# A change to a kernel

A Trainium2 kernel in Tile for eight cores. Each change is traced through the code before it is run; then its result is given, and at the end why.

## The inputs

From the reference program:

~~~python
D_MODEL = 2048
BATCH = 1
SEQ = 256
DEPTH = 2
N_MIXERS = 2
N_LAYERS_A = (DEPTH + 1) // 2
N_LAYERS_B = DEPTH // 2
CHUNK = 128
SGU_WIDTH = D_MODEL
SGU_GROUP = 128
SGU_HEADS = SGU_WIDTH // SGU_GROUP
SSM_WIDTH = D_MODEL
SSM_GROUP = 16
SSM_HEADS = SSM_WIDTH // SSM_GROUP
SSM_STATE = 64
DT_MIN = 1e-3
DT_MAX = 1e-1
FFN_HIDDEN = 5632
CONV_WIDTH = 3
EPS = 1e-6
kernel_name = 'hybrid_sgu_s5_convffn'
_first_inputs = setup_float32
~~~

The reference program's inputs, by name, type and shape, before any split over the cores:

~~~text
x: bfloat16 [1, 256, 2048]
norm_mix_g: bfloat16 [2, 2048]
norm_ffn_g: bfloat16 [2, 2048]
a_w_in: bfloat16 [1, 2048, 4096]
a_g_v: bfloat16 [1, 2048]
a_w_s: bfloat16 [1, 16, 128, 128]
a_b_s: bfloat16 [1, 16, 128]
a_w_out: bfloat16 [1, 2048, 2048]
b_w_in: bfloat16 [1, 2048, 2048]
b_a_re: bfloat16 [1, 128, 64]
b_a_im: bfloat16 [1, 128, 64]
b_log_dt: bfloat16 [1, 128]
b_b_re: bfloat16 [1, 128, 64, 16]
b_b_im: bfloat16 [1, 128, 64, 16]
b_c_re: bfloat16 [1, 128, 16, 64]
b_c_im: bfloat16 [1, 128, 16, 64]
b_d: bfloat16 [1, 2048]
b_w_glu: bfloat16 [1, 2048, 4096]
f_w_up: bfloat16 [2, 2048, 11264]
f_conv_w: bfloat16 [2, 3, 11264]
f_conv_b: bfloat16 [2, 11264]
f_w_down: bfloat16 [2, 5632, 2048]
final_g: bfloat16 [2048]
~~~

## The kernel

This version passes the check below. Parts that the changes do not touch are left out, as marked.

~~~python
import math
from concourse import mybir
import concourse.bass as bass
from concourse.masks import make_identity
BF = mybir.dt.bfloat16
F16 = mybir.dt.float16
F32 = mybir.dt.float32
I32 = mybir.dt.int32
ALU = mybir.AluOpType
ACTF = mybir.ActivationFunctionType
AX = mybir.AxisListType
ET = mybir.EngineType
G8 = [list(range(8))]
EPS = 1e-6
ALLAX = ("core_a", "core_b", "hbm")
HID = 704
FH = 5632
SQD = math.sqrt(2048.0)
TINY = 1e-30
US_TOP = 32768.0
def input_shard_spec():
    return {
# ... lines 23 to 37 left out
def kernel(tc, ins, outs):
    nc = tc.nc
    out = outs[0]
    V, S, P, T = nc.vector, nc.scalar, nc.gpsimd, nc.tensor
# ... lines 42 to 46 left out
    ):
        def psm(shape, dt=F32, name="pm"):
            return pm.tile(shape, dt, name=name, tag="pm")
        def psd(shape, dt=F32, name="pd"):
            return pd.tile(shape, dt, name=name, tag="pd")
        def const(shape, dt, name):
            return cp.tile(shape, dt, name=name)
        def work(shape, dt, name, tag=None, bufs=2):
            return kp.tile(shape, dt, name=name, tag=tag or name, bufs=bufs)
        pid = nc.sync.partition_id()
        bufN = [const([128, 8, 2, 130], F16, f"bufN{h}") for h in range(4)]
        bufH = [[const([128, 8, 2, 128], BF, f"bufH{h}{s}") for s in range(3)] for h in range(2)]
        NST = 8
        gst = [const([128, 8, 1], F32, f"gst{i}") for i in range(NST)]
        gst2 = [const([128, 8, 2], F32, f"gsu{i}") for i in range(2)]
        shared = [*bufN, *bufH[0], *bufH[1], *gst, *gst2]
        plain = lambda b: b[:].rearrange("p r m t -> p (r m t)")[:, 0:2048]
        as_rmt = lambda a: a.rearrange("p (r m t) -> p r m t", r=8, m=2)
        usb = [as_rmt(plain(bufN[2 + h])) for h in range(2)]
        gyb = [as_rmt(plain(bufN[h]).bitcast(BF)) for h in range(2)]
        bufF = [plain(bufN[h]).bitcast(BF).rearrange("p (r f) -> p r f", r=8) for h in range(2)]
        idb = const([128, 128], BF, "idb")
        make_identity(nc, idb[:])
        idf = const([128, 128], F32, "idf")
        V.tensor_copy(idf[:], idb[:])
        idh = const([128, 128], F16, "idh")
        V.tensor_copy(idh[:], idb[:])
        onf = const([128, 128], F32, "onf")
        V.memset(onf[:], 1.0)
        gmd = const([128, 1], F32, "gmd")
        mhalf = const([128, 1], F32, "mhalf")
        V.memset(mhalf[:], -0.5)
        ebase = const([128, 1], F32, "ebase")
        V.memset(ebase[:], math.e)
        hm = [[const([128, 2, 128], BF, f"hm{h}{s}") for s in range(3)] for h in range(2)]
        for h in range(2):
            P.memset(hm[h][2][64:128, 1, :], 0.0)
        nmsg = [const([128, 2, 130], F16, f"nmsg{h}") for h in range(2)]
        P.memset(nmsg[0][:, :, 0:2], 0.0)
        hres = const([128, 2, 2, 128], F32, "hres")
        htok = const([128, 2, 257], F32, "htok")
        P.memset(htok[:, :, 256:257], math.sqrt(256 * EPS))
        wA = const([128, 16, 768], BF, "wA")
        up0 = const([128, 16, 512], BF, "up0")
# ... lines 91 to 93 left out
        def carver(flat):
            at = [0]
            def carve(shape, dt):
                n = math.prod(shape) * (2 if dt in (F32, I32) else 1)
                a = flat[:, at[0]:at[0] + n]
                at[0] += n
                assert at[0] <= flat.shape[1], at
                if dt != BF:
                    a = a.bitcast(dt)
                if len(shape) == 1:
                    return a
                names = "abcde"[:len(shape)]
                return a.rearrange(f"p ({' '.join(names)}) -> p {' '.join(names)}", **dict(zip(names, shape)))
# ... lines 107 to 110 left out
        def wload(dst, src, depth=4):
            i = nc.sync.dma_start(dst, src)
            if len(pend) >= depth:
                tc.add_manual_dep(i.ins, pend[-depth].ins.name, mybir.DependencyInfo(mybir.DependencyClass.Sync, mybir.DependencyReason.DATA), reason="paced weights")
            pend.append(i)
        kpc = lambda a: a.rearrange("(k p) c -> p k c", p=128)
        def load_up(l, depth, part=slice(0, 4)):
            wu = ins["f_w_up"]
            for dst, c0, n in ((up0[:, :, 0:256], 0, 256), (up0[:, :, 256:512], FH, 256), (upg, 256, 448), (upv, FH + 256, 448))[part]:
                ks = 4 if n == 256 else 2
                for k0 in range(0, 16, ks):
                    wload(dst[:, k0:k0 + ks, :], kpc(wu[l, 128 * k0:128 * (k0 + ks), bass.ds(pid * HID + c0, n)]), depth)
        def load_dn(l, depth):
            wd = ins["f_w_down"][l].rearrange("(r q) c -> q r c", r=8)
            for i in range(6):
                n = 128 if i < 5 else 64
                for r in range(0, 8, 4):
                    wload(dn[0:n, r:r + 4, i, :], wd[128 * i:128 * i + n, r:r + 4], depth)
# ... lines 129 to 159 left out
        gfo = const([128, 256], BF, "gfo")
        cwr = in_dn([768], BF)[0:16]
        fcw, fcb = ins["f_conv_w"], ins["f_conv_b"]
        for i, (nm, l) in enumerate((("norm_ffn_g", 0), ("norm_mix_g", 1), ("norm_ffn_g", 1))):
            nc.sync.dma_start(gr[2 * i:2 * i + 2, :], ins[nm][l, bass.ds(pid * 256, 256)].rearrange("(k p) -> k p", p=128))
        nc.sync.dma_start(cwr[0:12, 0:704], fcw[:].rearrange("l v (g c) -> (l v g) c", g=2)[:, bass.ds(pid * HID, 704)])
        nc.sync.dma_start(cwr[12:16, 0:704], fcb[:].rearrange("l (g c) -> (l g) c", g=2)[:, bass.ds(pid * HID, 704)])
        for ri, nm in enumerate(("re", "im")):
            nc.sync.dma_start(braw[:, ri], ins["b_b_" + nm][0].rearrange("(q e) p c -> (e p) q c", e=2))
# ... lines 169 to 176 left out
        ):
            nsem = [0]
            def allgather(dst, src, pat):
                sem = cc.sems[nsem[0]]
                nsem[0] += 1
                inc = cc.remote_dma_broadcast_einops(dst, src, remote_sem=sem, repeat=pat)
                cc.wait_inc(sem, inc, acquire=[dst])
            nst = [0]
            def gather_stat(st):
                g = gst[nst[0] % NST]
                nst[0] += 1
                allgather(g[:], st, "R p f -> S p R f")
                return g[:].rearrange("p r f -> p (r f)")
            def rsq(src, name):
                r = work([128, 1], F32, name)
                P.tensor_tensor(r[:], src, mhalf[:], op=ALU.pow)
                return r
            def bcast_cols(r, scale, pool=psd):
                dg = work([128, 128], F32, "dg", tag="m5", bufs=6)
                V.tensor_scalar(dg[:], idf[:], r, scale, op0=ALU.mult, op1=ALU.mult)
                ps = pool([128, 128], name="rb")
                T.matmul(ps[:], onf[:], dg[:], start=True, stop=True)
                return ps
            def warm(n):
                ps = psm([128, 4, 128], name="warm")
                for _ in range(n):
                    T.matmul(ps[:], idb[:], idb[:].unsqueeze(1).to_broadcast([128, 4, 128]), start=True, stop=True)
            warm(8)
            xT, xsc = [], []
            xss = [work([128, 2], F32, "xss") for h in range(2)]
            def x_r(h, s1):
                r = rsq(s1, "xrr")
                dgb = work([128, 128], BF, "xdg", tag="m5", bufs=6)
                V.tensor_scalar(dgb[:], idb[:], r[:], None, op0=ALU.mult)
                r16 = work([128, 1], BF, "xr16")
                V.tensor_copy(r16[:], r[:])
                return r, r16, dgb
            def x_sc(r, r16):
                rc = work([128, 1], F32, "xrc")
                V.reciprocal(rc[:], r16[:])
                V.tensor_scalar(rc[:], rc[:], r[:], gmx[:, 0:1], op0=ALU.mult, op1=ALU.mult)
                xsc.append(rc)
            def x_turn(h, dgb, mid=None):
                t = plain(bufH[h][0]).bitcast(F16).rearrange("p (k t) -> p k t", k=16)
                for q in range(4):
                    if q == 2 and mid:
                        mid()
                    ps = psd([128, 4, 128])
                    for i in range(4):
                        k = 4 * q + i
                        T.matmul(ps[:, i, :], xr[h][:, 128 * k:128 * k + 128], dgb[:], start=True, stop=True)
                    for i in range(1):
                        S.activation(t[:, 4 * q + i, :], ps[:, i, :], ACTF.Copy, scale=g16[:, 4 * q + i:4 * q + i + 1])
                    V.tensor_tensor(t[:, 4 * q + 1:4 * q + 4, :], ps[:, 1:4, :], g16[:, 4 * q + 1:4 * q + 4].unsqueeze(2).to_broadcast([128, 3, 128]), op=ALU.mult)
                xT.append(t)
# ... lines 232 to 235 left out
            s1 = work([128, 1], F32, "xs1")
            V.scalar_tensor_tensor(s1[:], xss[0][:, 0:1], EPS, xss[0][:, 1:2], op0=ALU.add, op1=ALU.add)
            S.activation(j1, xr[1], ACTF.Square, scale=1.0 / SQD, accum_out=xss[1][:, 0:1])
            ga64 = const([64, 1], F32, "ga64")
            V.tensor_reduce(ga64[:], gr4[:], op=ALU.max, axis=AX.X, apply_absolute_value=True)
            ps = psm([1, 64])
            T.transpose(ps[:], ga64[:], idf[0:64, 0:64])
            ps16 = psm([128, 16], BF)
            T.transpose(ps16[:], gr4[0:16, :], idb[0:16, 0:16])
            gm1 = const([1, 4], F32, "gm1")
            V.tensor_reduce(gm1[:], ps[:].rearrange("p (g k) -> p g k", k=16), op=ALU.max, axis=AX.X)
            V.tensor_scalar(gm1[:], gm1[:], TINY, None, op0=ALU.max)
            ps = psm([128, 4])
            T.matmul(ps[:], onf[0:1, :], gm1[:], start=True, stop=True)
            x0 = x_r(0, s1[:])
            s1 = work([128, 1], F32, "xs1")
            V.tensor_scalar(s1[:], xss[1][:, 0:1], EPS, None, op0=ALU.add)
            gmx = const([128, 8], F32, "gmx")
            V.tensor_copy(gmx[:, 0:4].rearrange("p (l n) -> p n l", l=2), ps[:].rearrange("p (n l) -> p n l", n=2))
            V.reciprocal(gmx[:, 4:8], gmx[:, 0:4])
            g16 = const([128, 16], F32, "g16")
            V.tensor_scalar(g16[:], ps16[:], gmx[:, 4:5], None, op0=ALU.mult)
            s5 = {}
            def s5_prep():
                xT5 = const([128, 2, 8, 2, 128], BF, "xT5")
                kk = const([128, 8, 2, 128], BF, "kk")
                in_kk = carver(kk[:].rearrange("p n t c -> p (n t c)"))
                af = in_dn([3, 128], F32)[0:8]
                V.tensor_copy(af[:, 0:2, :], a3[:])
                V.tensor_copy(af[:, 2, :].rearrange("q (e p) -> q e p", e=2), ldt[:].unsqueeze(2).to_broadcast([8, 2, 64]))
                ps = psm([128, 3, 8])
                for i in range(3):
                    T.transpose(ps[:, i, :], af[:, i, :], idf[0:8, 0:8])
                pr3 = const([128, 3, 8], F32, "pr3")
                V.tensor_copy(pr3[:], ps[:])
                lr, li = pr3[:, 0, :], pr3[:, 1, :]
                dt = const([128, 8], F32, "dt")
                P.tensor_tensor(dt[:], ebase[:].to_broadcast([128, 8]), pr3[:, 2, :], op=ALU.pow)
                yield "dt"
                mhp = const([128, 2], F32, "mhp")
                i4 = idf[:].rearrange("p (q e c) -> p q e c", e=2, c=16)
                for e in range(2):
                    V.tensor_reduce(mhp[:, e:e + 1], i4[:, :, e, :], op=ALU.add, axis=AX.XY)
                mpr = const([128, 4], F32, "mpr")
                V.tensor_reduce(mpr[:], idf[:].rearrange("p (q c) -> p q c", c=32), op=ALU.add, axis=AX.X)
                yield "mask"
                NM = 9 + 33
                mi32 = const([128, NM], I32, "mi32")
                P.iota(mi32[:, 0:9], pattern=[[1, 9]], base=0, channel_multiplier=0)
                P.iota(mi32[:, 9:NM], pattern=[[8, 33]], base=-8, channel_multiplier=0)
                mul = const([128, NM], F32, "mul")
                V.tensor_copy(mul[:], mi32[:])
                MAGIC = 12582912.0
                def frac(dst, src, tmp):
                    V.tensor_scalar(tmp, src, MAGIC, None, op0=ALU.add)
                    V.tensor_scalar(tmp, tmp, -MAGIC, None, op0=ALU.add)
                    V.tensor_tensor(dst, src, tmp, op=ALU.subtract)
                sm = lambda nm: const([128, 8], F32, nm)
                dl, f0, tp8 = sm("dl"), sm("f0"), sm("tp8")
                V.tensor_tensor(dl[:], dt[:], lr, op=ALU.mult)
                V.tensor_tensor(f0[:], dt[:], li, op=ALU.mult)
                yield "c"
                V.tensor_scalar(f0[:], f0[:], 1.0 / (2 * math.pi), None, op0=ALU.mult)
                yield "c"
                frac(f0[:], f0[:], tp8[:])
                yield "c"
                ang = const([128, 2, 8, NM], F32, "ang")
                tmpa = in_dn([2, 8, NM], F32)
                V.tensor_tensor(ang[:, 0], f0[:].unsqueeze(2).to_broadcast([128, 8, NM]), mul[:].unsqueeze(1).to_broadcast([128, 8, NM]), op=ALU.mult)
                yield "c"
                V.tensor_scalar(ang[:, 1], ang[:, 0], 0.25, None, op0=ALU.add)
                yield "c"
                frac(ang[:], ang[:], tmpa)
                yield "c"
                mag = const([128, 8, 9], F32, "mag")
                V.memset(mag[:, :, 0:1], 1.0)
                P.tensor_tensor(mag[:, :, 1], ebase[:].to_broadcast([128, 8]), dl[:], op=ALU.pow)
                for n in (1, 2, 4):
                    V.tensor_tensor(mag[:, :, n + 1:2 * n + 1], mag[:, :, 1:n + 1], mag[:, :, n:n + 1].to_broadcast([128, 8, n]), op=ALU.mult)
                yield "mag"
                S.activation(ang[:], ang[:], ACTF.Sin, scale=6.2831850)
                yield "sin"
                pw = const([128, 2, 8, 9], F32, "pw")
                V.tensor_tensor(pw[:, 0], mag[:], ang[:, 1, :, 0:9], op=ALU.mult)
                V.tensor_tensor(pw[:, 1], mag[:], ang[:, 0, :, 0:9], op=ALU.mult)
                pw16 = const([128, 2, 9, 8], F16, "pw16")
                V.tensor_copy(pw16[:].rearrange("p r n q -> p r q n"), pw[:])
                rotc = ang[:, 1, :, 9:NM]
                rneg = const([128, 8, 33], F32, "rneg")
                V.tensor_scalar(rneg[:], ang[:, 0, :, 9:NM], -1.0, None, op0=ALU.mult)
                rsn = (rneg[:], ang[:, 0, :, 9:NM])
                smul = const([128, 2, 8, 17], F32, "smul")
                V.memset(smul[:], 0.0)
                for ri in range(2):
                    V.tensor_copy(smul[:, ri, :, 1:17], mag[:, :, 8:9].to_broadcast([128, 8, 16]))
                yield "pw"
                den, am1, q1, q2, qr, qi = sm("den"), sm("am1"), sm("q1"), sm("q2"), sm("qr"), sm("qi")
                ai_ = pw[:, 1, :, 1]
                V.tensor_tensor(den[:], lr, lr, op=ALU.mult)
                V.tensor_tensor(q1[:], li, li, op=ALU.mult)
                V.tensor_tensor(den[:], den[:], q1[:], op=ALU.add)
                V.reciprocal(den[:], den[:])
                V.tensor_scalar(am1[:], pw[:, 0, :, 1], -1.0, None, op0=ALU.add)
                V.tensor_tensor(q1[:], am1[:], lr, op=ALU.mult)
                V.tensor_tensor(q2[:], ai_, li, op=ALU.mult)
                V.tensor_tensor(q1[:], q1[:], q2[:], op=ALU.add)
                V.tensor_tensor(qr[:], q1[:], den[:], op=ALU.mult)
                V.tensor_tensor(q1[:], ai_, lr, op=ALU.mult)
                V.tensor_tensor(q2[:], am1[:], li, op=ALU.mult)
                V.tensor_tensor(q1[:], q1[:], q2[:], op=ALU.subtract)
                V.tensor_tensor(qi[:], q1[:], den[:], op=ALU.mult)
                yield "q"
                bb = in_kk([2, 8, 16], F32)
                bt = in_kk([2, 8, 16], F32)
# ... lines 350 to 354 left out
                V.tensor_tensor(bt[:, 1], braw[:, 0], b3(qi[:]), op=ALU.mult)
                V.tensor_tensor(bb[:, 1], bt[:, 0], bt[:, 1], op=ALU.add)
                def normed(a, mh, nm):
                    mx = const([128, 1], F32, nm + "nrm")
                    V.tensor_reduce(mx[:], a.rearrange("p r q c -> p (r q c)"), op=ALU.max, axis=AX.X, apply_absolute_value=True)
                    V.tensor_scalar(mx[:], mx[:], TINY, None, op0=ALU.max)
                    ri_ = const([128, 1], F32, nm + "nrr")
                    V.reciprocal(ri_[:], mx[:])
                    a16 = in_kk([2, 16, 8], F16)
                    V.tensor_scalar(a16.rearrange("p r c q -> p r q c"), a, ri_[:], None, op0=ALU.mult)
                    m2 = const([128, 2, 2], F32, nm + "nm2")
                    V.tensor_scalar(m2[:, 0], mh, mx[:], None, op0=ALU.mult)
                    V.tensor_scalar(m2[:, 1], mh, mx[:], -1.0, op0=ALU.mult, op1=ALU.mult)
                    return a16, m2
# ... lines 369 to 386 left out
                tab = xT5[:].rearrange("p r n t c -> p (r n t c)").bitcast(F16).rearrange("p (r a n c q) -> p r a n c q", r=2, a=2, n=8, q=8)
                def power_apply(dst, src, p0, neg):
                    a16, m2 = src
                    bt4 = lambda a: a.unsqueeze(1).to_broadcast([128, 8, 16, 8])
# ... lines 391 to 426 left out
            prep = s5_prep()
            def step(n=1):
                for _ in range(n):
                    next(prep, None)
            def step_to(label):
                while next(prep, label) != label:
                    pass
            vt, ut, uvst = [], [], []
            sts = [work([128, 2], F32, "uvst") for h in range(2)]
            def uv_mm(h, c0):
                ps = psm([128, 256], name="psuv")
                for k in range(16):
                    T.matmul(ps[:], xT[h][:, k, :], wA[:, k, c0:c0 + 256], start=k == 0, stop=k == 15)
                return ps
            def u_part(h):
                ps = uv_mm(h, 0)
                u = in_dn([256], F32)
                S.activation(u[:], ps[:], ACTF.Gelu_apprx_tanh, scale=xsc[h][:])
                ut.append(u)
            def u_max(h):
                um = work([128, 1], F32, "um")
                V.tensor_reduce(um[:], ut[h][:], op=ALU.max, axis=AX.X, apply_absolute_value=True)
                V.tensor_scalar(sts[h][:, 1:2], um[:], sbd[:], TINY, op0=ALU.mult, op1=ALU.max)
            def v_part(h):
                v = in_dn([257], F32)
                P.memset(v[:, 256:257], math.sqrt(256 * EPS))
                ps = uv_mm(h, 256)
                S.activation(v[:, 0:256], ps[:], ACTF.Gelu_apprx_tanh, scale=xsc[h][:])
                vj = plain(bufH[1][1 + h]).bitcast(F32)[:, 0:257]
                S.activation(vj, v[:], ACTF.Square, scale=1.0 / SQD, accum_out=sts[h][:, 0:1])
                vt.append(v[:, 0:256])
            def uv_stat(h):
                allgather(gst2[h][:], sts[h][:], "R p f -> S p R f")
            finv = {}
            def spatial(h):
                rv = rsq(reduce1(nc, work, gst2[h][:, :, 0], ALU.add, "vs1"), "rv")
                bd = reduce1(nc, work, gst2[h][:, :, 1], ALU.max, "bd")
                f = work([128, 1], F32, "f")
                V.reciprocal(f[:], bd)
                vr = work([128, 256], F16, "vr", tag="m5", bufs=6)
                V.tensor_scalar(vr[:], vt[h], rv[:], None, op0=ALU.mult)
                V.tensor_scalar(ut[h][:], ut[h][:], f[:], US_TOP, op0=ALU.mult, op1=ALU.mult)
                ps = psm([128, 256], name="pss")
                for i in range(2):
                    T.matmul(ps[:, 128 * i:128 * i + 128], wsT[:, i, :], vr[:, 128 * i:128 * i + 128], start=True, stop=True)
                sg = work([128, 256], F32, "sg", tag="t1k", bufs=5)
                V.tensor_tensor(sg[:], ps[:], gvb[:], op=ALU.mult)
                us = work([128, 256], F16, "us", tag="m5", bufs=6)
                for i in range(2):
                    sl = slice(128 * i, 128 * i + 128)
                    V.scalar_tensor_tensor(us[:, sl], sg[:, sl], bsT[:, i:i + 1], ut[h][:, sl], op0=ALU.add, op1=ALU.mult)
                ps = psm([128, 2, 128], F16, name="pst")
                for i in range(2):
                    T.transpose(ps[:, i, :], us[:, 128 * i:128 * i + 128], idh[:])
                um = work([128, 2, 128], F16, "usm", tag="m5", bufs=6)
                S.copy(um[:], ps[:])
                allgather(usb[h], um[:], "R p m t -> S p R m t")
                ps = bcast_cols(bd, 1.0 / US_TOP)
                fi = in_dn([128], F32)
                S.copy(fi[:], ps[:])
                finv[h] = fi
            x1 = []
            x_turn(0, x0[2], lambda: x1.extend(x_r(1, s1[:])))
            x_sc(*x0[0:2])
            u_part(0)
            x_turn(1, x1[2])
            v_part(0)
            x_sc(*x1[0:2])
            gvm = const([128, 2], F32, "gvm")
            V.tensor_reduce(gvm[:], gvb[:].rearrange("p (h d) -> p h d", h=2), op=ALU.max, axis=AX.X, apply_absolute_value=True)
            wl1 = const([128, 2], F32, "wl1")
            V.tensor_reduce(wl1[:], wsr[:], op=ALU.add, axis=AX.X, apply_absolute_value=True)
            V.scalar_tensor_tensor(wl1[:], wl1[:], 46.0, gvm[:], op0=ALU.mult, op1=ALU.mult)
            ps = psm([128, 2], BF)
            T.transpose(ps[:], bsr[:], idb[0:2, 0:2])
            bsT = const([128, 2], F32, "bsT")
            V.tensor_copy(bsT[:], ps[:])
            bab = const([128, 2], F32, "bab")
            V.tensor_reduce(bab[:], bsT[:].unsqueeze(2), op=ALU.max, axis=AX.X, apply_absolute_value=True)
            V.tensor_tensor(wl1[:], wl1[:], bab[:], op=ALU.add)
            sbd = const([128, 1], F32, "sbd")
            V.tensor_reduce(sbd[:], wl1[:], op=ALU.max, axis=AX.X)
            u_max(0)
            uv_stat(0)
            step_to("dt")
            wsT = const([128, 2, 128], BF, "wsT")
            ps = psm([128, 2, 128], BF)
            for i in range(2):
                T.transpose(ps[:, i, :], wsr[:, i, :], idb[:])
            V.tensor_copy(wsT[:], ps[:])
            P.affine_select(out=wsT[:], in_=wsT[:], pattern=[[0, 2], [1, 128]], compare_op=ALU.is_ge, fill=0.0, base=0, channel_multiplier=-1)
            u_part(1)
            v_part(1)
            step_to("mag")
            u_max(1)
            uv_stat(1)
            step_to("sin")
            warm(2)
            spatial(0)
            for h in range(2):
                ps = psm([128, 2, 128], BF)
                for m in range(2):
                    T.transpose(ps[:, m, :], xsh[:, h, 128 * m:128 * m + 128], idb[:])
                V.tensor_copy(hres[:, h], ps[:])
            load_up(0, 3, slice(3, 4))
            warm(4)
            spatial(1)
            step_to("pw")
            ps = psm([128, 8], BF)
            T.transpose(ps[:], gr[:], idb[0:8, 0:8])
            gT = const([128, 8], F32, "gT")
            V.tensor_copy(gT[:], ps[:])
            for i in range(3):
                V.tensor_scalar(gT[:, 2 * i:2 * i + 2], gT[:, 2 * i:2 * i + 2], gmx[:, 5 + i:6 + i], None, op0=ALU.mult)
            stt, ghs, sqs, rr = {}, {}, {}, {}
            def pub_sq(h, gi):
                sq = work([128, 2, 128], F32, "sq", tag="t1k", bufs=5)
                S.activation(sq[:], hres[:, h], ACTF.Square)
                gh = work([128, 2, 128], F32, "gh")
                for m in range(2):
                    S.activation(gh[:, m, :], hres[:, h, m, :], ACTF.Copy, scale=gT[:, 2 * gi + m:2 * gi + m + 1])
                sqs[h], ghs[h] = sq, gh
            def pub_st(h):
                ps = psd([128, 1], name="pst")
                for m in range(2):
                    T.matmul(ps[:], sqs[h][:, m, :], onf[:, 0:1], start=m == 0, stop=m == 1)
                st = work([128, 1], F32, "hst")
                V.tensor_scalar(st[:], ps[:], 1.0 / 2048, EPS / 8, op0=ALU.mult, op1=ALU.add)
                stt[h] = gather_stat(st[:])
            def pub_r(h):
                rr[h] = rsq(reduce1(nc, work, stt[h], ALU.add, "hs1"), "hr")
            def pub_msg(h, dst):
                rb = bcast_cols(rr[h][:], 1.0)
                if h == 1:
                    V.tensor_copy(nmsg[1][:, :, 0:2], nmsg[0][:, :, 128:130])
                V.tensor_tensor(nmsg[h][:, :, 2:130], ghs[h][:], rb[:].unsqueeze(1).to_broadcast([128, 2, 128]), op=ALU.mult)
                allgather(dst[:], nmsg[h][:], "R p m t -> S p R m t")
            flat = lambda b: b[:].rearrange("p r m t -> p (r m) t")
            def a_out_mm(h):
                ps = psm([128, 2, 128])
                w = usb[h].rearrange("p r m t -> p (r m) t")
                for m in range(2):
                    for k in range(16):
                        T.matmul(ps[:, m, :], wA[:, k, 512 + 128 * m:640 + 128 * m], w[:, k, :], start=k == 0, stop=k == 15)
                return ps
            def a_out_resid(h, ps):
                tmp = work([128, 2, 128], F32, "tmp", tag="t1k", bufs=5)
                V.tensor_tensor(tmp[:], ps[:], finv[h].unsqueeze(1).to_broadcast([128, 2, 128]), op=ALU.mult)
                V.tensor_tensor(hres[:, h], hres[:, h], tmp[:], op=ALU.add)
            unfinished = []
            def up_flush():
                while unfinished:
                    unfinished.pop()()
            pups = {}
            def up_mm(l, h, i):
                hn = flat(bufN[h] if l == 0 else bufN[2 + h])
                if i < 5:
                    if i < 2:
                        wg, wv = up0[:, :, 128 * i:128 * i + 128], up0[:, :, 256 + 128 * i:384 + 128 * i]
                    else:
                        wg, wv = upg[:, :, 128 * i - 256:128 * i - 128], upv[:, :, 128 * i - 256:128 * i - 128]
                    ps = psm([128, 2, 130], name="pup")
                    for a, w in enumerate((wg, wv)):
                        for k in range(16):
                            T.matmul(ps[:, a, :], w[:, k, :], hn[:, k, :], start=k == 0, stop=k == 15)
                    zs = [(ps[:, a, :], cw[:, i, l, a, :]) for a in range(2)]
                else:
                    ps = psm([128, 130], name="pup")
                    for k in range(16):
                        T.matmul(ps[0:64, :], upg[:, k, 384:448], hn[:, k, :], start=k == 0, stop=k == 15)
                        T.matmul(ps[64:128, :], upv[:, k, 384:448], hn[:, k, :], start=k == 0, stop=k == 15)
                    zs = [(ps[:], cmx[:, l, :])]
                pups[h] = zs
            def up_post(l, h, i):
                zs = pups[h]
                accs = [work([128, 128], F32, "acc", bufs=6) for _ in zs]
                for acc, (z, c) in zip(accs, zs):
                    S.activation(acc[:], z[:, 2:130], ACTF.Identity, scale=c[:, 2:3], bias=c[:, 3:4])
                for k in (1, 0):
                    for acc, (z, c) in zip(accs, zs):
                        V.scalar_tensor_tensor(acc[:], z[:, k:k + 128], c[:, k:k + 1], acc[:], op0=ALU.mult, op1=ALU.add)
                th = work([128, 128], F32, "th", bufs=3)
                n = 128 if i < 5 else 64
                gate, tv = accs[0][0:n, :], th[0:n, :]
                S.activation(tv, gate, ACTF.Tanh, scale=0.5)
                up_flush()
                def finish():
                    if i < 5:
                        val = accs[1][:]
                    else:
                        vl = work([64, 128], F32, "vl")
                        V.tensor_copy(vl[:], accs[0][64:128, :])
                        val = vl[:]
                    V.scalar_tensor_tensor(tv, tv, 1.0, gate, op0=ALU.add, op1=ALU.mult)
                    V.tensor_tensor(hm[h][i // 2][0:n, i % 2, :], tv, val, op=ALU.mult)
                    if i % 2:
                        allgather(bufH[h][i // 2][:], hm[h][i // 2][:], "R p m t -> S p R m t")
                unfinished.append(finish)
                if i == 5:
                    up_flush()
            dps = {}
            def dn_T(h, s):
                if s == 0:
                    dps[h] = [psd([128, 128], name=f"pd{m}") for m in range(2)]
                for m in range(2):
                    for r in range(8):
                        for i in range(2):
                            T.matmul(dps[h][m][:], dn[:, r, 2 * s + i, 128 * m:128 * m + 128], bufH[h][s][:, r, i, :],
                                     start=s == 0 and r == 0 and i == 0, stop=s == 2 and r == 7 and i == 1)
            def dn_resid(h):
                for m in range(2):
                    V.tensor_tensor(hres[:, h, m, :], hres[:, h, m, :], dps[h][m][:], op=ALU.add)
            def dn_tok(h, s):
                if s == 0:
                    dps[h] = psd([128, 256], name="pdt")
                for r in range(8):
                    for i in range(2):
                        T.matmul(dps[h][:], bufH[h][s][:, r, i, :], dn[:, r, 2 * s + i, :],
                                 start=s == 0 and r == 0 and i == 0, stop=s == 2 and r == 7 and i == 1)
            def dn_tok_resid(h):
                V.tensor_tensor(htok[:, h, 0:256], htok[:, h, 0:256], dps[h][:], op=ALU.add)
            def s5_u(h):
                ps = psm([128, 2, 128])
                hT = flat(s5["src"][h])[:, :, 2:130]
                for t in range(2):
                    for k in range(16):
                        T.matmul(ps[:, t, :], wA[:, k, 128 * t:128 * t + 128], hT[:, k, :], start=k == 0, stop=k == 15)
                ub = work([128, 2, 16, 8], BF, "ub", tag="m5", bufs=6)
                S.activation(ub[:].rearrange("p t k j -> p t (k j)"), ps[:], ACTF.Copy, scale=gmx[:, 2:3])
                u32 = work([128, 2, 128], F32, "u32")
                S.activation(u32[:], ps[:], ACTF.Copy, scale=gmx[:, 2:3])
                s5[h] = (u32, ub)
            def s5_states(h):
                u32, ub = s5[h]
                sq = [(psd if q < 2 else psm)([128, 2, 2, 16], name=f"sq{q}") for q in range(4)]
                for t in range(2):
                    for ri in range(2):
                        for j in range(8):
                            for q in range(4):
                                rr = slice(32 * q, 32 * q + 32)
                                T.matmul(sq[q][:, ri, t, :], s5["xT5"][rr, ri, 7 - j, t, :], ub[rr, t, :, j], start=j == 0, stop=j == 7)
                yp = [psm([128, 16, 8], name=f"yp{t}") for t in range(2)]
                for t in range(2):
                    for n in range(8):
# ... lines 671 to 690 left out
            def s5_rot(h):
                u32, yp, t1, t2 = s5[h]
                gg = s5["g"]
                hb = work([128, 2, 8, 16], BF, "hb", tag="m5", bufs=6)
                c0 = 16 * h
                for ri in range(2):
                    V.tensor_tensor(t1[:, ri], gg[:, ri, :, 0:16], s5["rotc"][:, :, c0:c0 + 16], op=ALU.mult)
                    V.tensor_tensor(t2[:, ri], gg[:, ri, :, 0:16], s5["rsn"][ri][:, :, c0:c0 + 16], op=ALU.mult)
                for ri in range(2):
                    V.tensor_tensor(hb[:, ri], t1[:, ri], t2[:, 1 - ri], op=ALU.subtract)
                s5[h] = (u32, yp, hb)
            def s5_out(h):
# ... lines 703 to 709 left out
                for t in range(2):
                    V.scalar_tensor_tensor(y[:, t, :], u32[:, t, :], gT[:, 6 + t:7 + t], yp[t][:].rearrange("p k j -> p (k j)"), op0=ALU.mult, op1=ALU.add)
                gy = work([128, 2, 128], BF, "gy", tag="m5", bufs=6)
                S.activation(gy[:], y[:], ACTF.Gelu_apprx_tanh)
                allgather(gyb[h], gy[:], "R p m t -> S p R m t")
            def glu(h):
                yT = gyb[h].rearrange("p r m t -> p (r m) t")
                pg = [psm([128, 2, 128], name=f"pg{gv}") for gv in range(2)]
                for gv in (1, 0):
                    for m in range(2):
                        for k in range(16):
                            c = 256 + 256 * gv + 128 * m
                            T.matmul(pg[gv][:, m, :], wA[:, k, c:c + 128], yT[:, k, :], start=k == 0, stop=k == 15)
                s5["pg", h] = pg
            def glu_post(h):
                pg = s5["pg", h]
                th = work([128, 2, 128], F32, "gth", tag="t1k", bufs=5)
                S.activation(th[:], pg[1][:], ACTF.Tanh, scale=0.5)
                fm = lambda a: a.rearrange("p m t -> p (m t)")
                V.scalar_tensor_tensor(fm(th[:]), fm(th[:]), 1.0, fm(pg[0][:]), op0=ALU.add, op1=ALU.mult)
                V.scalar_tensor_tensor(fm(hres[:, h]), fm(th[:]), 0.5, fm(hres[:, h]), op0=ALU.mult, op1=ALU.add)
            def to_tok(h):
                ps = psd([128, 2, 128], name="ptk")
                for m in range(2):
                    T.transpose(ps[:, m, :], hres[:, h, m, :], idf[:])
                S.copy(htok[:, h, 0:256], ps[:].rearrange("p m t -> p (m t)"))
            def final_a(h):
                msg = work([128, 256], BF, "fmsg", tag="m5", bufs=6)
                V.tensor_tensor(msg[:], htok[:, h, 0:256], gfo[:], op=ALU.mult)
                st = work([128, 1], F32, "fst")
                fj = plain(bufH[0][0]).bitcast(F32)[:, 0:257]
                S.activation(fj, htok[:, h, :], ACTF.Square, scale=1.0 / SQD, accum_out=st[:])
                stt[h] = gather_stat(st[:])
                allgather(bufF[h], msg[:], "R p f -> S p R f")
            def final_b(h):
                r = rsq(reduce1(nc, work, stt[h], ALU.add, "fs1"), "fr")
                ot = s5["xT5"][:, h].rearrange("p n t c -> p (n t c)")
                hff = bufF[h].rearrange("p r f -> p (r f)")
                for q in range(2):
                    sl = slice(1024 * q, 1024 * q + 1024)
                    V.tensor_scalar(ot[:, sl], hff[:, sl], r[:], None, op0=ALU.mult)
                    nc.sync.dma_start(out[0, 128 * h:128 * h + 128, sl], ot[:, sl])
            warm(6)
            step_to("q")
            pa = [a_out_mm(0), a_out_mm(1)]
            a_out_resid(0, pa[0])
            pub_sq(0, 0)
            pub_st(0)
            a_out_resid(1, pa[1])
            pub_sq(1, 0)
            pub_st(1)
            step_to("bb")
            warm(6)
            pub_r(0)
            pub_msg(0, bufN[0])
            warm(3)
            pub_r(1)
            pub_msg(1, bufN[1])
            V.tensor_copy(cwr[:, 704:768], cwr[:, 640:704])
            ps = psm([128, 6, 16], BF)
            for i in range(6):
                T.transpose(ps[:, i, :], cwr[:, 128 * i:128 * i + 128], idb[0:16, 0:16])
            cw = const([128, 6, 2, 2, 4], F32, "cw")
            for l in range(2):
                V.tensor_copy(cw[:, :, l, :, 0:3], ps[:, :, 6 * l:6 * l + 6].rearrange("p i (v g) -> p i g v", g=2))
            V.tensor_copy(cw[:, :, :, :, 3], ps[:, :, 12:16].rearrange("p i (l g) -> p i l g", g=2))
            V.tensor_scalar(cw[:, :, :, 1, :], cw[:, :, :, 1, :], 0.5, None, op0=ALU.mult)
            for l in range(2):
                V.tensor_scalar(cw[:, :, l, :, 0:3], cw[:, :, l, :, 0:3], gmx[:, 2 * l + 1:2 * l + 2], None, op0=ALU.mult)
            cmx = const([128, 2, 4], F32, "cmx")
            for g in range(2):
                V.tensor_copy(cmx[64 * g:64 * g + 64], cw[64 * g:64 * g + 64, 5, :, g, :])
            step_to("ce")
            P.memset(dn[64:128, :, 5, :], 0.0)
            load_dn(0, 3)
            wload(wA[:, :, 0:256], kpc(ins["b_w_in"][0]), 2)
            for gv in range(2):
                wload(wA[:, :, 256 + 256 * gv:512 + 256 * gv], kpc(ins["b_w_glu"][0, :, bass.ds(pid * 256 + 2048 * gv, 256)]), 2)
            warm(6)
            def up(l, h, i):
                up_mm(l, h, i)
                up_post(l, h, i)
            for i in range(6):
                up(0, 0, i)
                step(1 if i < 2 else 2)
            for i in range(2):
                up(0, 1, i)
                step(2)
            for s in range(3):
                dn_T(0, s)
                step(3)
            dn_resid(0)
            pub_sq(0, 1)
            up_mm(0, 1, 2)
            pub_st(0)
            up_post(0, 1, 2)
            up_mm(0, 1, 3)
            pub_r(0)
            up_post(0, 1, 3)
            up_mm(0, 1, 4)
            pub_msg(0, bufN[2])
            up_post(0, 1, 4)
            up(0, 1, 5)
            step(40)
            load_up(1, 2)
            s5["src"] = [bufN[2], bufN[3]]
            dn_T(1, 0)
            s5_u(0)
# ... lines 818 to 825 left out
            pub_st(1)
            warm(8)
            pub_r(1)
            pub_msg(1, bufN[3])
# ... lines 830 to 837 left out
            to_tok(0)
            warm(4)
            pub_msg(0, bufN[2])
            s5_out(1)
            warm(6)
            up(1, 0, 0)
            up(1, 0, 1)
            glu(1)
            glu_post(1)
            pub_sq(1, 2)
            up(1, 0, 2)
            pub_st(1)
            up(1, 0, 3)
            pub_r(1)
            up(1, 0, 4)
            to_tok(1)
            pub_msg(1, bufN[3])
            up(1, 0, 5)
            up(1, 1, 0)
            up(1, 1, 1)
# ... lines 858 to 870 left out
            final_b(1)
def reduce1(nc, work, src, op, name):
    t = work([128, 1], mybir.dt.float32, name)
    nc.vector.tensor_reduce(t[:], src, op=op, axis=mybir.AxisListType.X)
    return t[:]
~~~

## The check

Each version is built for the chip and then run in the instruction-level simulator with its race detector on. The run must end, and the outputs must be finite and agree with the reference within bounds. A version can fail by a data race, a semaphore race, a deadlock, NaN or inf, wrong values, a read of memory that it has not written, or a refusal by the build. The simulator fills memory that was never written with NaN and refuses most reads of bytes that still belong to an earlier tile. Tile gives a tile its slot at its first write; tiles of one tag take their slots in the order in which the code first writes them, while other ready work may be reordered; a deadlock over slots is found when the kernel is built.

## Change 1, to the kernel above

~~~diff
--- before.py
+++ after.py
@@ -68,9 +68,7 @@
         idb = const([128, 128], BF, "idb")
         make_identity(nc, idb[:])
         idf = const([128, 128], F32, "idf")
-        V.tensor_copy(idf[:], idb[:])
         idh = const([128, 128], F16, "idh")
-        V.tensor_copy(idh[:], idb[:])
         onf = const([128, 128], F32, "onf")
         V.memset(onf[:], 1.0)
         gmd = const([128, 1], F32, "gmd")
@@ -201,6 +199,20 @@
                 ps = psm([128, 4, 128], name="warm")
                 for _ in range(n):
                     T.matmul(ps[:], idb[:], idb[:].unsqueeze(1).to_broadcast([128, 4, 128]), start=True, stop=True)
+            V.tensor_copy(idf[:], idb[:])
+            V.tensor_copy(idh[:], idb[:])
+            mhp = const([128, 2], F32, "mhp")
+            i4 = idf[:].rearrange("p (q e c) -> p q e c", e=2, c=16)
+            for e in range(2):
+                V.tensor_reduce(mhp[:, e:e + 1], i4[:, :, e, :], op=ALU.add, axis=AX.XY)
+            mpr = const([128, 4], F32, "mpr")
+            V.tensor_reduce(mpr[:], idf[:].rearrange("p (q c) -> p q c", c=32), op=ALU.add, axis=AX.X)
+            NM = 9 + 33
+            mi32 = const([128, NM], I32, "mi32")
+            P.iota(mi32[:, 0:9], pattern=[[1, 9]], base=0, channel_multiplier=0)
+            P.iota(mi32[:, 9:NM], pattern=[[8, 33]], base=-8, channel_multiplier=0)
+            mul = const([128, NM], F32, "mul")
+            V.tensor_copy(mul[:], mi32[:])
             warm(8)
             xT, xsc = [], []
             xss = [work([128, 2], F32, "xss") for h in range(2)]
@@ -263,39 +275,24 @@
                 af = in_dn([3, 128], F32)[0:8]
                 V.tensor_copy(af[:, 0:2, :], a3[:])
                 V.tensor_copy(af[:, 2, :].rearrange("q (e p) -> q e p", e=2), ldt[:].unsqueeze(2).to_broadcast([8, 2, 64]))
+                yield "af"
                 ps = psm([128, 3, 8])
                 for i in range(3):
                     T.transpose(ps[:, i, :], af[:, i, :], idf[0:8, 0:8])
                 pr3 = const([128, 3, 8], F32, "pr3")
-                V.tensor_copy(pr3[:], ps[:])
+                S.copy(pr3[:], ps[:])
                 lr, li = pr3[:, 0, :], pr3[:, 1, :]
                 dt = const([128, 8], F32, "dt")
                 P.tensor_tensor(dt[:], ebase[:].to_broadcast([128, 8]), pr3[:, 2, :], op=ALU.pow)
                 yield "dt"
-                mhp = const([128, 2], F32, "mhp")
-                i4 = idf[:].rearrange("p (q e c) -> p q e c", e=2, c=16)
-                for e in range(2):
-                    V.tensor_reduce(mhp[:, e:e + 1], i4[:, :, e, :], op=ALU.add, axis=AX.XY)
-                mpr = const([128, 4], F32, "mpr")
-                V.tensor_reduce(mpr[:], idf[:].rearrange("p (q c) -> p q c", c=32), op=ALU.add, axis=AX.X)
-                yield "mask"
-                NM = 9 + 33
-                mi32 = const([128, NM], I32, "mi32")
-                P.iota(mi32[:, 0:9], pattern=[[1, 9]], base=0, channel_multiplier=0)
-                P.iota(mi32[:, 9:NM], pattern=[[8, 33]], base=-8, channel_multiplier=0)
-                mul = const([128, NM], F32, "mul")
-                V.tensor_copy(mul[:], mi32[:])
                 MAGIC = 12582912.0
                 def frac(dst, src, tmp):
-                    V.tensor_scalar(tmp, src, MAGIC, None, op0=ALU.add)
-                    V.tensor_scalar(tmp, tmp, -MAGIC, None, op0=ALU.add)
+                    V.tensor_scalar(tmp, src, MAGIC, -MAGIC, op0=ALU.add, op1=ALU.add)
                     V.tensor_tensor(dst, src, tmp, op=ALU.subtract)
                 sm = lambda nm: const([128, 8], F32, nm)
                 dl, f0, tp8 = sm("dl"), sm("f0"), sm("tp8")
                 V.tensor_tensor(dl[:], dt[:], lr, op=ALU.mult)
-                V.tensor_tensor(f0[:], dt[:], li, op=ALU.mult)
-                yield "c"
-                V.tensor_scalar(f0[:], f0[:], 1.0 / (2 * math.pi), None, op0=ALU.mult)
+                V.scalar_tensor_tensor(f0[:], dt[:], 1.0 / (2 * math.pi), li, op0=ALU.mult, op1=ALU.mult)
                 yield "c"
                 frac(f0[:], f0[:], tp8[:])
                 yield "c"
@@ -310,6 +307,7 @@
                 mag = const([128, 8, 9], F32, "mag")
                 V.memset(mag[:, :, 0:1], 1.0)
                 P.tensor_tensor(mag[:, :, 1], ebase[:].to_broadcast([128, 8]), dl[:], op=ALU.pow)
+                yield "mag1"
                 for n in (1, 2, 4):
                     V.tensor_tensor(mag[:, :, n + 1:2 * n + 1], mag[:, :, 1:n + 1], mag[:, :, n:n + 1].to_broadcast([128, 8, n]), op=ALU.mult)
                 yield "mag"
@@ -485,10 +483,14 @@
                 fi = in_dn([128], F32)
                 S.copy(fi[:], ps[:])
                 finv[h] = fi
+            warm(1)
             x1 = []
             x_turn(0, x0[2], lambda: x1.extend(x_r(1, s1[:])))
+            step_to("af")
             x_sc(*x0[0:2])
+            warm(2)
             u_part(0)
+            step_to("dt")
             x_turn(1, x1[2])
             v_part(0)
             x_sc(*x1[0:2])
@@ -508,20 +510,20 @@
             V.tensor_reduce(sbd[:], wl1[:], op=ALU.max, axis=AX.X)
             u_max(0)
             uv_stat(0)
-            step_to("dt")
+            step_to("c")
+            u_part(1)
+            v_part(1)
+            step(1)
+            u_max(1)
+            step_to("mag1")
+            uv_stat(1)
+            step_to("sin")
             wsT = const([128, 2, 128], BF, "wsT")
             ps = psm([128, 2, 128], BF)
             for i in range(2):
                 T.transpose(ps[:, i, :], wsr[:, i, :], idb[:])
             V.tensor_copy(wsT[:], ps[:])
             P.affine_select(out=wsT[:], in_=wsT[:], pattern=[[0, 2], [1, 128]], compare_op=ALU.is_ge, fill=0.0, base=0, channel_multiplier=-1)
-            u_part(1)
-            v_part(1)
-            step_to("mag")
-            u_max(1)
-            uv_stat(1)
-            step_to("sin")
-            warm(2)
             spatial(0)
             for h in range(2):
                 ps = psm([128, 2, 128], BF)
@@ -617,8 +619,9 @@
                         vl = work([64, 128], F32, "vl")
                         V.tensor_copy(vl[:], accs[0][64:128, :])
                         val = vl[:]
-                    V.scalar_tensor_tensor(tv, tv, 1.0, gate, op0=ALU.add, op1=ALU.mult)
-                    V.tensor_tensor(hm[h][i // 2][0:n, i % 2, :], tv, val, op=ALU.mult)
+                    E = P if l == 0 else V
+                    E.scalar_tensor_tensor(tv, tv, 1.0, gate, op0=ALU.add, op1=ALU.mult)
+                    E.tensor_tensor(hm[h][i // 2][0:n, i % 2, :], tv, val, op=ALU.mult)
                     if i % 2:
                         allgather(bufH[h][i // 2][:], hm[h][i // 2][:], "R p m t -> S p R m t")
                 unfinished.append(finish)
@@ -760,44 +763,47 @@
             pub_st(1)
             step_to("bb")
             warm(6)
+            V.tensor_copy(cwr[:, 704:768], cwr[:, 640:704])
+            pcw = psm([128, 6, 16], BF)
+            for i in range(6):
+                T.transpose(pcw[:, i, :], cwr[:, 128 * i:128 * i + 128], idb[0:16, 0:16])
             pub_r(0)
             pub_msg(0, bufN[0])
             warm(3)
             pub_r(1)
             pub_msg(1, bufN[1])
-            V.tensor_copy(cwr[:, 704:768], cwr[:, 640:704])
-            ps = psm([128, 6, 16], BF)
-            for i in range(6):
-                T.transpose(ps[:, i, :], cwr[:, 128 * i:128 * i + 128], idb[0:16, 0:16])
             cw = const([128, 6, 2, 2, 4], F32, "cw")
             for l in range(2):
-                V.tensor_copy(cw[:, :, l, :, 0:3], ps[:, :, 6 * l:6 * l + 6].rearrange("p i (v g) -> p i g v", g=2))
-            V.tensor_copy(cw[:, :, :, :, 3], ps[:, :, 12:16].rearrange("p i (l g) -> p i l g", g=2))
+                V.tensor_copy(cw[:, :, l, :, 0:3], pcw[:, :, 6 * l:6 * l + 6].rearrange("p i (v g) -> p i g v", g=2))
+            V.tensor_copy(cw[:, :, :, :, 3], pcw[:, :, 12:16].rearrange("p i (l g) -> p i l g", g=2))
             V.tensor_scalar(cw[:, :, :, 1, :], cw[:, :, :, 1, :], 0.5, None, op0=ALU.mult)
             for l in range(2):
                 V.tensor_scalar(cw[:, :, l, :, 0:3], cw[:, :, l, :, 0:3], gmx[:, 2 * l + 1:2 * l + 2], None, op0=ALU.mult)
             cmx = const([128, 2, 4], F32, "cmx")
             for g in range(2):
                 V.tensor_copy(cmx[64 * g:64 * g + 64], cw[64 * g:64 * g + 64, 5, :, g, :])
+            warm(4)
+            def up(l, h, i):
+                up_mm(l, h, i)
+                up_post(l, h, i)
+            up(0, 0, 0)
+            up_mm(0, 0, 1)
             step_to("ce")
+            up_post(0, 0, 1)
             P.memset(dn[64:128, :, 5, :], 0.0)
             load_dn(0, 3)
             wload(wA[:, :, 0:256], kpc(ins["b_w_in"][0]), 2)
             for gv in range(2):
                 wload(wA[:, :, 256 + 256 * gv:512 + 256 * gv], kpc(ins["b_w_glu"][0, :, bass.ds(pid * 256 + 2048 * gv, 256)]), 2)
-            warm(6)
-            def up(l, h, i):
-                up_mm(l, h, i)
-                up_post(l, h, i)
-            for i in range(6):
+            for i in range(2, 6):
                 up(0, 0, i)
-                step(1 if i < 2 else 2)
+                step(2)
             for i in range(2):
                 up(0, 1, i)
-                step(2)
+                step(1)
             for s in range(3):
                 dn_T(0, s)
-                step(3)
+                step(2)
             dn_resid(0)
             pub_sq(0, 1)
             up_mm(0, 1, 2)
~~~

### Trace

1. Hunks in the diff's order.
 - Setup: the copies into `idf` and `idh` leave the top.
 - After `warm`: those copies return, followed by `mhp`, `i4`, `mpr`, `NM`, `mi32` and `mul`, taken out of `s5_prep`.
 - `s5_prep`, first part: new `yield "af"`; `pr3` is filled by `S.copy`; label "mask" is gone; `frac` uses one two-op `tensor_scalar`; `f0` uses one `scalar_tensor_tensor` and one "c" yield goes.
 - `s5_prep`, `mag`: new `yield "mag1"`.
 - Mixer start: `warm(1)`, `warm(2)`, `step_to("af")` and `step_to("dt")` are placed around `x_turn` and `u_part`.
 - Mixer middle: `u_part(1)`, `v_part(1)`, `u_max(1)` and `uv_stat(1)` precede the `wsT` block; `warm(2)` goes.
 - `up_post`: the two `finish` operations run on GpSimd for `l == 0`.
 - FFN start: `pcw` (tag "pm") is written before `pub_r(0)`; `up(0,0,0)` and `up_mm(0,0,1)` precede `step_to("ce")`; step counts shrink.

2. Identity copies. Does anything read `idf` or `idh` before the new place? Printed readers are `bcast_cols`, the `ga64` transpose, `af` transposes, `spatial` and `to_tok`. All are executed after the new copies; `bcast_cols` is only defined earlier. `warm` and `x_r` read `idb`, which did not move. Some setup lines are left out; no printed line reads either tile there.

3. Moved constants. `i4` views `idf`, whose copy is four lines above. `mhp` is written column by column for e = 0, 1, and `mpr` whole. `mi32[:, 0:9]` and `mi32[:, 9:42]` cover all 42 columns before `V.tensor_copy(mul[:], mi32[:])`. The generator reads `NM` and `mul` from the enclosing function, and no printed line in the generator assigns those names any more. The tiles keep their names and shapes, so SBUF use does not grow.

4. Generator labels. `step_to` advances until the label appears, and would silently exhaust the generator if a label had already passed. The new label order is af, dt, c (f0), c (frac), c (ang 0), c (ang 1), c (frac ang), mag1, mag, sin, pw, q. The calls run: "af"; "dt"; "c", stopping after `f0`; `step(1)`, stopping after `frac(f0)`; "mag1", passing three "c" yields; "sin", passing "mag"; then "pw", "q", "bb", "ce" as before. No call asks for a passed label, and none asks for "mask".

5. Remaining steps. Old count after "ce": 1+1+2·4 = 10, then 4, then 9, total 23, plus `step(40)` = 63. New: 4·2 = 8, then 2, then 6, total 16, plus 40 = 56. Does the generator end within 56? Its tail is left out, so the number of yields after "ce" is not printed. `step(40)` stands as a final flush in front of `s5_u(0)`, and nothing printed suggests more than 56 yields. This remains a small residual risk.

6. `pr3` and the arithmetic. The transposes fill `ps[:, i, :]` for i = 0..2, 24 fp32 columns in one bank. The Trainium skill's page on PSUM gives ScalarE a read of any dtype, so `S.copy` is legal; the output is fp32 SBUF. For `frac`, is there fp32 rounding between the two adds? The Trainium skill's page on VectorE describes chained slices, each with an fp32 ALU; op0 and op1 take successive slices. So src + 12582912 rounds to an integer before the subtraction. `f0` becomes (dt·c)·li in place of (dt·li)·c, a difference of a rounding or so. It is then multiplied by at most 8·32−8 = 248, so the angle moves by a tiny fraction.

7. Scratch in `dn`. `af` is now carved after no `u` or `v` of the mixer; `u` and `v` of h = 0 get other offsets. Could a view become misaligned or overflow? Carver units are 2 bytes: `af` takes 3·128·2 = 768, `u` 512, `v` 514, `tmpa` 2·8·42·2 = 1344, all even, so 4-byte starts are kept. The set of carves and their sum are unchanged, so the assertion sees the same final offset. Each `u` and `v` is still written whole before its reads: `v[:, 256:257]` by the memset, the rest by the activation.

8. Mixer order. `u_max(0)` needs `sbd`, written just before. `u_max(1)` follows `u_part(1)`, and `uv_stat(1)` follows both writers of `sts[1]` (`v_part(1)` fills column 0, `u_max(1)` column 1). `wsT` is transposed, copied and masked before `spatial(0)` reads it. Semaphore indices come from call order: `uv_stat(0)`, `uv_stat(1)`, `spatial(0)`, `spatial(1)` remain in that order, so all cores count the same index for each gather. The Sin activation still has its input from `frac(ang...)`. Tag "m5" is written in its old order, since no moved block allocates from it.

9. GpSimd in `finish`. Are operands legal? `tv` and `gate` are `work` tiles in SBUF, `val` is an acc or `vl`, and `hm` is SBUF; PSUM is read only by the `acc` activations and the VectorE tap accumulations. For i = 5, n = 64, and `vl` has already been brought to partitions 0–63 by `V.tensor_copy`. The immediate 1.0, add and mult are ordinary, and `P.tensor_tensor` is already used by this kernel. The Trainium skill does not say whether `scalar_tensor_tensor` itself is accepted on GpSimd, so a build refusal stays possible.

10. Ordering of that GpSimd pair. The second instruction reads `tv` that the first wrote, over the same partitions. The Trainium skill's GPSIMD page warns that cores are not ordered against each other; here each core rereads its own 16-partition share, and the tracked dependency supplies waits anyway. The gather reads `hm` through tracked accesses. The zero half `hm[h][2][64:128, 1, :]` is disjoint from the write to `[0:64]`. The gather for s = 0 is issued when `finish` of i = 1 is flushed, in `up_post(0, 0, 2)`, so its place among the gathers is the same.

11. `pcw` lifetime. Its bank is held across both `pub_msg` calls and `warm(3)`. `pub_msg` draws its bank from "pd" through `bcast_cols`; `warm(3)` needs a second "pm" slot. `s5_states` itself uses two `sq` and two `yp` tiles of "pm", so there are likely at least four slots. `pcw`'s last reads, into `cw`, take their data from `pcw` alone. `cwr[:, 704:768]` is copied before the transposes read it.

12. Early `up`. `up_mm(0,0,0)` reads `up0` and `bufN[0]`, whose gather is already issued; `up_post` reads `cw`, already scaled. `up_mm(0,0,1)` leaves one "pm" slot held over `step_to("ce")`, released by `up_post(0,0,1)`. Could that starve the generator? The lines between "bb" and "ce" are partly left out; they would have to hold every remaining slot at once. Pieces i = 0 and 1 hold four of six `acc` buffers and two of three `th`. `pups[0]` is not overwritten between the mm and its post.

13. Overwrites after "ce". `P.memset(dn[64:128, :, 5, :], 0.0)` and `load_dn` still follow the `cwr` transposes, the `finv` reads in `a_out_resid` and `step_to("ce")`. `wA` is reloaded after both `a_out_mm` calls. `up_mm` never reads `dn` or `wA`, so the earlier ups add no conflict there.

14. Weighing. No printed line shows a failure. The residual risks are the acceptance of `scalar_tensor_tensor` on GpSimd, the hidden yields behind the smaller step counts, and the slot held over "ce". The riskiest new access is the GpSimd write of `hm`, closed by SBUF-only operands on matching partitions and tracked reads in `allgather`. The forecast is a pass.

Verdict before the run: it passes the check (chance of passing: 82 in 100).

### Result

The version was refused by the build.

~~~text
ValueError: I-881: Engine Pool is invalid for TensorScalarPtr instruction. Must be DVE. A scalar_tensor_tensor runs only on the Vector engine (DVE), and the compiler refuses the program. Use nc.vector.scalar_tensor_tensor
~~~

## Trying a fix

Step 9 left this refusal open: I-881 bars `E.scalar_tensor_tensor` in `finish`, since `E` is `P`, the message's Pool, for `l == 0`. The fused operation must go back to `V`; `E.tensor_tensor` can stay on GpSimd, keeping that offload. No other printed line issues `scalar_tensor_tensor` on `P`.

~~~diff
--- before.py
+++ after.py
@@ -621,5 +621,5 @@
                         val = vl[:]
                     E = P if l == 0 else V
-                    E.scalar_tensor_tensor(tv, tv, 1.0, gate, op0=ALU.add, op1=ALU.mult)
+                    V.scalar_tensor_tensor(tv, tv, 1.0, gate, op0=ALU.add, op1=ALU.mult)
                     E.tensor_tensor(hm[h][i // 2][0:n, i % 2, :], tv, val, op=ALU.mult)
                     if i % 2:
~~~

The only printed `scalar_tensor_tensor` that could reach GpSimd now runs on VectorE, where the original kernel ran it. The remaining `E.tensor_tensor` reads SBUF only, and the tracked write of `tv` makes it wait for VectorE. No tile or count is added. The refusal may have hidden a fault: the 56 steps after "ce", down from 63, or the "pm" slot held over `step_to("ce")`. Both rest on left-out lines, so a pass is likely but not certain. Chance of passing: 85 in 100.

The patched version passed the check.

The pass confirms that the refusal came from the fused operation's engine, and that neither 56 steps after "ce" nor the "pm" slot held over `step_to("ce")` fails this check. The patch cures the fault for the check. It gives up only the fused half of the GpSimd offload; `E.tensor_tensor` still runs there for `l == 0`. No other printed place needs mending, and the patched version was not run on a chip.

## Why change 1 failed

The rule that decides the case comes from the message: `scalar_tensor_tensor` is an operation of the Vector engine alone. Operand placement plays no part, since `tv` and `gate` lie in SBUF, which GpSimd may access. In the earlier passing kernel the same call stood on `V`, and that protected it.

On a chip. The build refuses this version, so no program exists and nothing reaches a chip.

The trace in hindsight. Step 9 found the deciding line but went wrong in weighing it. It called "The immediate 1.0, add and mult" ordinary, tested the operands' memory, and took comfort that "`P.tensor_tensor` is already used by this kernel". That is a different instruction. It did say that "a build refusal stays possible", yet step 14 ranked the GpSimd write of `hm` as the riskiest new access and forecast a pass. Its sentence "No printed line shows a failure" is false: the changed line `E.scalar_tensor_tensor(tv, tv, 1.0, gate, op0=ALU.add, op1=ALU.mult)` is printed, and it is the one refused. The printed kernel gave a hint: every other printed `scalar_tensor_tensor` is on `V`, while `P` carries `tensor_tensor`, `memset`, `iota` and `affine_select`. That pattern suggests the restriction without proving it; the rule itself comes from the message. The patched version still writes `hm` from GpSimd for `l == 0` and passes, so that access was not the fault.

Two smaller slips decide nothing. Step 2's list of readers of `idf` leaves out the `mhp` and `mpr` reductions, which step 3 covers. Step 3 miscounts: the copy into `idf` stands three lines above `i4`, not four.

To carry over. When a change moves an instruction to another engine, check that the engine accepts that very operation, apart from whether it can reach the operands. `scalar_tensor_tensor` is refused on GpSimd, though `tensor_tensor` is accepted there.
